# A change to a kernel

A Trainium2 kernel in Tile. Each change is traced through the code before it is run; then its result is given, and at the end why.

## The inputs

From the reference program:

~~~python
D_MODEL = 1024
BATCH = 1
SEQ = 256
DEPTH = 2
CHUNK = 64
Q_BLOCK = 128
EPS = 1e-6
MAX_OFFSET = 4096
HG_HEADS = 4
HG_DK = 128
HG_DV = 128
HG_WIDTH = HG_HEADS * HG_DV
MLA_HEADS = 8
MLA_NOPE = 64
MLA_ROPE = 32
MLA_V = 64
MLA_Q_LORA = 384
MLA_KV_LORA = 256
MLA_DQK = MLA_NOPE + MLA_ROPE
MLA_WIDTH = MLA_HEADS * MLA_V
ROPE_BASE = 10000.0
N_EXPERTS = 16
N_GROUPS = 4
EXPERTS_PER_GROUP = N_EXPERTS // N_GROUPS
TOPK_GROUPS = 1
TOP_K = 2
D_EXPERT = 512
IN_SIZES = (HG_HEADS * HG_DK,
            HG_HEADS * HG_DK,
            HG_HEADS * HG_DV,
            HG_WIDTH,
            MLA_Q_LORA,
            MLA_KV_LORA,
            MLA_ROPE,
            2 * D_MODEL)
IN_COLS = int(sum(IN_SIZES))
IN_SPLITS = tuple(int(v) for v in np.cumsum(IN_SIZES)[:-1])
GRID_W = 64
CTX_LEN = 256
N_MIXERS = 4
BLOCK = 128
WINDOW = 128
WIN_HEADS = 16
WIN_KV = 4
WIN_HD = 64
AX_HEADS = 8
AX_KV = 2
AX_HD = 128
ML_HEADS = 4
ML_DK = 128
ML_DV = 256
ML_CHUNK = 128
D_FF = 2816
def setup_inputs(seed=0):
    out = dict(first_inputs(seed))
    for name, value in second_inputs(seed + 1).items():
        if name != "x":
            out[name + "_2"] = value
    return out
def setup_inputs(seed=0):
    import zlib
    import numpy as np
    out = dict(_drawn_inputs(seed))
    spreads = {}
    factors = {'norm1_g': 3.889,
     'hg_lb_logits': 3.277,
     'hg_norm_g': 3.274,
     'q_norm_g': 3.676,
     'kv_norm_g': 5.863,
     'win_q_norm_2': 8.0,
     'win_k_norm_2': 8.0,
     'win_sink_2': 8.0}
    for name, (base, spread) in spreads.items():
        noise = np.random.default_rng([zlib.crc32(name.encode()), seed]).standard_normal(out[name].shape)
        drawn = base * np.exp(spread * noise) if base else spread * noise
        out[name] = jnp.asarray(drawn.astype(out[name].dtype))
    for name, factor in factors.items():
        out[name] = (out[name] * factor).astype(out[name].dtype)
    return out
~~~

## The kernel

This version passes the check below. Parts that the changes do not touch are left out, as marked.

~~~python
from contextlib import ExitStack, contextmanager, nullcontext
import numpy as np
import concourse.bass as bass
import concourse.tile as tile
from concourse import mybir
from concourse._compat import with_exitstack
F32 = mybir.dt.float32
F32R = mybir.dt.float32r
BF = mybir.dt.bfloat16
I32 = mybir.dt.int32
AF = mybir.ActivationFunctionType
OP = mybir.AluOpType
# ... lines 13 to 16 left out
KD = D // 128
EPS = 1e-6
NE = 16
SL = 64
# ... lines 21 to 35 left out
def _tables(which):
# ... lines 37 to 43 left out
        at = sum(x.shape[1] for x in parts)
# ... lines 45 to 58 left out
        same = p[:, None] // m == p[None, :] // m
# ... lines 60 to 63 left out
    put("slots", np.broadcast_to(1 + np.arange(SL), (128, SL)))
# ... lines 65 to 87 left out
def tile_kernel(ctx, tc, A, out, dbg=None, stop=None):
    nc = tc.nc
    uid = [0]
    def nm(p="t"):
        uid[0] += 1
        return f"{p}_{uid[0]}"
    def pool(name, bufs=1, space=None, es=ctx, side=None):
        kw = dict(name=name, bufs=bufs)
# ... lines 96 to 99 left out
        return es.enter_context(tc.tile_pool(reuse_waits="tile", **kw))
# ... lines 101 to 104 left out
    ring = pool("ring", bufs=6)
# ... lines 106 to 110 left out
    def early(n):
        p = tc.cur_priority
        tc.cur_priority = p - n
        yield
# ... lines 115 to 152 left out
        at = 0
# ... lines 154 to 233 left out
    for b, at, v in ((0, SLOTS - 1, 0), (1, SLOTS - 1, 1), (1, SLOTS + 15, 2)):
# ... lines 235 to 325 left out
    def gain(key, part, gname, goff, name, v=0, t=None, half=None):
# ... lines 327 to 330 left out
        ks = slice(4 * hs[0], 4 * hs[-1] + 4)
        V.scalar_tensor_tensor(t[:, ks], mods[key].t[:, v, 8 * part:8 * part + 8][:, ks], 1.0, colr(gname, goff, KD)[:, ks], op0=OP.add,
# ... lines 333 to 358 left out
    def norm_stats(x, pp, sp, also):
# ... lines 360 to 365 left out
        r = sp.tile([128, T], F32, name=nm("rs"), tag="rs", bufs=1)
# ... lines 367 to 371 left out
    def norm_split(x, gn, sh, pp, sp, w, hh=None, hl=None, before=None, late=None, r=None):
# ... lines 373 to 395 left out
        else:
# ... lines 397 to 404 left out
            r1 = sp.tile([128, T], F32, name=nm("r1"), tag="r1", bufs=1)
            r = sp.tile([128, T], F32, name=nm("rs"), tag="rs", bufs=1)
# ... lines 407 to 436 left out
        r, at = [], 0
# ... lines 438 to 472 left out
    def token_mix(l):
        key = (0, l)
        with ExitStack() as es:
# ... lines 476 to 482 left out
            bufs = {"t1": 6, "z": 6, "t2": 4, "ad": 1, "mk": 1, "at": 2, "st3": 2, "kpe": 1, "rq": 1, "tb": 1, "sm": 4}
            class SP:
                def tile(self, shape, dt, name=None, tag=None, bufs=None, bufs_=bufs):
                    tag = {"sq": "t1", "rs": "t1", "adas": "ad", "s2": "t2", "p": "t2", "pT": "t2", "adar": "sm"}.get(tag, tag)
                    return (sq_ if tag in mixing else sp_).tile(shape, dt, name=name, tag=tag, bufs=bufs_[tag])
# ... lines 488 to 491 left out
            class PP:
                def tile(self, shape, dt, name=None, tag=None):
                    return pp.tile(shape, dt, name=name, tag=tag, bufs={"ps": 1, "ad": 1, "mm": 3, "lv": 2, "o": 1}[tag])
# ... lines 495 to 511 left out
            def first_mods():
                del todo[:4]
                t = ctile([128, KD], name="gn1_0")
                for half in range(2):
# ... lines 516 to 518 left out
                    yield half, gain(key, 1, "norm1_g", 0, None, t=t, half=half)
# ... lines 520 to 631 left out
            def recur(s):
                r = R[s]
                po = P.tile([128, 2, T], F32, name=nm("o"), tag="o")
                for i in range(2):
                    for t in range(2):
# ... lines 637 to 644 left out
                        at = sp.tile([128, 128], F32, name=nm("at"), tag="at")
# ... lines 646 to 653 left out
                        yield
# ... lines 655 to 756 left out
            def attend():
                for hb in range(4):
# ... lines 759 to 778 left out
                    yield
# ... lines 780 to 873 left out
                    V.tensor_copy(gainp[32 * b:32 * b + 32, v].rearrange("p (i q) -> p i q", i=2),
                                  tp2[0:32, 0:64].rearrange("p (q v i b) -> p v b i q", q=4, v=2, i=2)[:, v, b])
            V.tensor_tensor(wrg, wrt, experts.gn[:, :, None].to_broadcast([128, KD, NE]), OP.mult)
            for k in range(KD):
                PE.matmul(lg[:, 64:64 + NE], mod(key, 3, k).to_broadcast([128, 128]), wrt[:, k], start=(k == 0), stop=(k == KD - 1), skip_group_check=True)
            S.copy(logit0, lg[:, 64:64 + NE])
            for n in range(4):
                ps = dense2(P, split_w(load_w(A["w_out"][l], 0, 8, 256 * n, 256), hlp, 8), mga, 8)
                for e in range(2):
                    k = 2 * n + e
                    V.scalar_tensor_tensor(xT[:, k], ps[:, e], mod(key, 2, k), xT[:, k], op0=OP.mult, op1=OP.add)
                    squares(k)
                    for t in range(2):
                        PE.matmul(lg[:, NE * t:NE * t + NE], xT[:, k, 128 * t:128 * t + 128], wrg[:, k], start=False, stop=(k == KD - 1), skip_group_check=True)
                ada(f"o{n}")
            S.copy(lgs, lg[:, 0:2 * NE].rearrange("p (t e) -> p t e", t=2))
        dump(f"x_tm{l}", xT)
        return experts
    class Experts:
        def __init__(self, l):
            self.l, self.es, self.n = l, ExitStack(), 0
            self.order = [(0, 0, i) for i in range(4)]
            for e in range(1, NE):
                self.order += [(e, 0, i) for i in range(4)] + [(e - 1, 1, i) for i in range(2)]
            self.order += [(NE - 1, 1, i) for i in range(2)]
            self.issued = 0
            self.wts = {}
            self.ext = pool(nm("ringx"), 4, es=self.es)
        def early(self):
            rings.insert(0, self.ext)
            self.ahead(1)
            rings.remove(self.ext)
        def turns(self, es):
            widen(es, 6)
            rings.extend([self.ext] * 4)
            es.callback(lambda: [rings.remove(self.ext) for _ in range(4)])
        def spare(self):
            n = len(rings)
            for p in range(len(self.order) - 6, len(self.order)):
                if rings[p % n] is ring:
                    last = [x % n for x in range(len(self.order) - 6, len(self.order))]
                    i = next(i for i in range(n) if i not in last and rings[i] is not ring)
                    rings[p % n], rings[i] = rings[i], rings[p % n]
        def ahead(self, n):
            l = self.l
            while n > 0 and self.order:
                e, j, i = self.order.pop(0)
                self.n += 1
                if j and e == NE - 1:
                    w = wtile(4, 512)
                    for h in range(2):
                        nc.sync.dma_start(w[:, 2 * h:2 * h + 2],
                                          A["w_down"][l, e][256 * h:256 * h + 256, 512 * i:512 * i + 512].rearrange("(p k) n -> p k n", k=2))
                else:
                    w = load_runs(A["w_down"][l, e], 256 * i, 2) if j else load_runs(A["w_up" if i % 2 else "w_gate"][l, e], 512 * (i // 2), 4)
                self.wts.setdefault((e, j), []).append(w)
                n -= 1
    def moe(l, experts):
        key = (0, l)
        with ExitStack() as es:
            es.enter_context(experts.es)
            wts = experts.wts
            experts.turns(es)
            mp = pool("moe", 1, es=es)
            sp = pool("moes", 2, es=es)
            pp = pool("moep", 1, PSUM, es)
            def ps_(tag="gu", shape=(128, 512)):
                return pp.tile(list(shape), F32, name=nm("ps"), tag=tag, bufs={"gu": 2, "t": 1, "y": 1, "yT": 1}[tag])
            class PP:
                def tile(self, shape, dt, name=None, tag=None):
                    return ps_("gu")
            P = PP()
            xps = ps_("yT", (128, KD, T)).rearrange("p (t a) b -> p t (a b)", t=2)
            for k in range(KD):
                for t in range(2):
                    PE.transpose(xps[:, t, 128 * k:128 * k + 128], xT[:, k, 128 * t:128 * t + 128], ident)
            rt = mp.tile([128, 4, 2, NE], F32, name="rt")
            sc_, bi, cmb, pos = (rt[:, i] for i in range(4))
            for t in range(2):
                V.scalar_tensor_tensor(sc_[:, t], lgs[:, t], rtok[:, t:t + 1], logit0, op0=OP.mult, op1=OP.add)
# ... lines 954 to 960 stand in the diff
            mx = mp.tile([128, 2, 2], F32, name="mx")
            b4 = bi.rearrange("p t (g e) -> p (t g) e", e=4)
            g4 = ws[:, 4].rearrange("p (t g) -> p t g", t=2)
            def ahead(m, v):
                n = m.shape[1]
                V.tensor_tensor(m, v[:, :, :, None].to_broadcast([128, n, 4, 4]), v[:, :, None, :].to_broadcast([128, n, 4, 4]), OP.is_ge)
            def ahead_low(m, v):
                n = m.shape[1]
                for i in range(1, 4):
                    V.tensor_tensor(m[:, :, i, 0:i], v[:, :, i:i + 1].to_broadcast([128, n, i]), v[:, :, 0:i], OP.is_gt)
            ahead(be, b4)
            V.tensor_tensor(pw6[:, :, 0:3], b4[:, :, 0:3], b4[:, :, 1:4], OP.add)
            V.tensor_tensor(pw6[:, :, 3:5], b4[:, :, 0:2], b4[:, :, 2:4], OP.add)
            V.tensor_tensor(pw6[:, :, 5:6], b4[:, :, 0:1], b4[:, :, 3:4], OP.add)
            ahead_low(be, b4)
            V.tensor_reduce(ws[:, 4], pw6, axis=AX.X, op=OP.max)
            wins = ws[:, 0:4].rearrange("p i n -> p (i n)").rearrange("p (n e) -> p n e", e=4)
            V.tensor_reduce(wins, be, axis=AX.X, op=OP.add)
            ahead(bg, g4)
            V.tensor_scalar(wins, wins, 2.5, None, op0=OP.is_gt)
            ahead_low(bg, g4)
            gw = ws[:, 5].rearrange("p (t g) -> p t g", t=2)
            V.tensor_reduce(gw, bg, axis=AX.X, op=OP.add)
            V.tensor_scalar(gw, gw, 3.5, None, op0=OP.is_gt)
            mkb = mp.tile([128, 2, NE], BF, name="mkb")
            V.tensor_tensor(mkb.rearrange("p t (g e) -> p (t g) e", e=4), wins, ws[:, 5][:, :, None].to_broadcast([128, 8, 4]), OP.mult)
            pc = ps_("t")
            PE.matmul(pc[:, 0:16], trib, mkb[:, 0], start=True, stop=True, skip_group_check=True)
            PE.matmul(pc[:, 16:32], onesb, mkb[:, 0], start=False, stop=False, skip_group_check=True)
            PE.matmul(pc[:, 16:32], trib, mkb[:, 1], start=False, stop=True, skip_group_check=True)
            PE.matmul(pc[:, 32:48], onesb, mkb[:, 0], start=False, stop=False, skip_group_check=True)
            PE.matmul(pc[:, 32:48], onesb, mkb[:, 1], start=False, stop=True, skip_group_check=True)
            cnt = mp.tile([1, NE], I32, name="cnt")
            V.tensor_copy(cnt, pc[0:1, 32:48])
            V.scalar_tensor_tensor(pos, pc[:, 0:32].rearrange("p (t e) -> p t e", t=2), 1.0, mkb, op0=OP.add, op1=OP.mult)
            V.tensor_tensor(cmb, mkb, sc_, OP.mult)
            V.tensor_reduce(mx[:, 0], cmb, axis=AX.X, op=OP.add)
            V.reciprocal(mx[:, 1], mx[:, 0])
            V.tensor_tensor(cmb, cmb, mx[:, 1][:, :, None].to_broadcast([128, 2, NE]), OP.mult)
            dump(f"cmb{l}", cmb)
            ht = [mp.tile([128, 2, D], F32R, name=f"ht{i}") for i in range(2)]
            slots = C("slots")
            def rows(g):
                for t in range(2):
                    sl = slice(512 * g, 512 * g + 512)
                    x_ = xps[:, t, sl].rearrange("p (c k) -> p k c", k=4)
                    h_, l_ = [x[:, t, sl].rearrange("p (k c) -> p k c", k=4) for x in ht]
                    S.activation(h_, x_, AF.Copy, scale=rtok[:, t:t + 1])
                    V.scalar_tensor_tensor(l_, x_, rtok[:, t:t + 1], h_.bitcast(F32), op0=OP.mult, op1=OP.subtract)
            rows(0)
            tc.keep_in_program_order(S.preload_act_table_set("silu_and_others"))
            def gained(dst, ps, k0, n):
                for i in range(n):
                    k = k0 + i
                    if k % 2:
                        S.activation(dst[:, k], ps[:, i], AF.Identity, scale=gainp[:, 0, k:k + 1], bias=gainp[:, 1, k:k + 1])
                    else:
                        V.tensor_scalar(dst[:, k], ps[:, i], gainp[:, 0, k:k + 1], gainp[:, 1, k:k + 1], op0=OP.mult, op1=OP.add)
            def gather(dst, cols_, ks):
                for k0 in ks:
                    ps = ps_("gu")
                    for k in range(k0, k0 + 2):
                        for t in range(2):
                            for i in range(2):
                                PE.matmul(ps[:, (k - k0) * T:(k - k0) * T + T], ht[i][:, t, 128 * k:128 * k + 128], cols_(t),
                                          start=(k == k0 and t == 0 and i == 0), stop=(t == 1 and i == 1), skip_group_check=True)
                    gained(dst, ps.rearrange("p (k n) -> p k n", n=T), k0, 2)
            def scatter_tab(pg, e, pt, w, n=2):
                pw = sp.tile([128, 2, n, 128 // n], F32, name=nm("pw"), tag="pw", bufs=1)
                ps = ps_("t")
                for t in range(2):
                    V.tensor_scalar(pw[:, t], pg(t).bitcast(F32)[:, None, :].to_broadcast([128, n, 128 // n]), cmb[:, t, e:e + 1], None, op0=OP.mult)
                    PE.transpose(ps[:, 128 * t:128 * t + 128], pw[:, t].rearrange("p a b -> p (a b)"), ident)
                j = sp.tile([128, T], BF, name=nm("jk"), tag="jk", bufs=1)
                S.activation(j, ps[:, :T], AF.Copy, accum_out=w)
                V.tensor_scalar(pt, ps[:, :T], 0.0, None, op0=OP.is_gt)
            def gate_up(ps, xg, off, wg, wu, ks=range(KD)):
                for k in ks:
                    PE.matmul(ps[0:64], xg[:, k, off:off + SL], wg[k // 4][:, k % 4], start=(k == 0), stop=(k == KD - 1), skip_group_check=True)
                    m = PE.matmul(ps[64:128], xg[:, k, off:off + SL], wu[k // 4][:, k % 4], start=(k == 0), stop=(k == KD - 1), skip_group_check=True)
                return m
            def gate_up_few(ps, xg, off, wg, wu, ks=range(KD)):
                for k in ks:
                    for i, w in enumerate((wg, wu)):
                        for c in range(2):
                            r = 64 * i + 32 * c
                            m = PE.matmul(ps[r:r + 32, 0:256], xg[:, k, off:off + SL // 2], w[k // 4][:, k % 4, 256 * c:256 * c + 256],
                                          start=(k == 0), stop=(k == KD - 1), skip_group_check=True)
                return m
            def swiglu(ps, tag):
                n = ps.shape[1]
                x_ = sp.tile([128, 512], F32, name=nm("gx"), tag=tag, bufs=1)[64:128, 0:n]
# ... lines 1053 to 1055 left out
            def turn(x_, he):
                pt = ps_("t")
                for j in range(4):
                    PE.transpose(pt[:, SL * j:SL * j + SL], x_[:, 256 * (j // 2):256 * (j // 2) + 256].rearrange("p (c k) -> p k c", k=2)[:, j % 2],
                                 ident[64:128, 64:128])
                V.tensor_copy(he, pt[:, :4 * SL].rearrange("p (j s) -> p j s", j=4))
            def turn_few(x_, he, pad=False):
                if pad:
                    V.memset(he[:, :, SL // 2:], 0.0)
                pt = ps_("t")
                for j in range(2):
                    PE.transpose(pt[:, SL * j:SL * j + SL], x_.rearrange("p (c k) -> p k c", k=2)[:, j], ident[64:128, 64:128])
                V.tensor_copy(he[:, :, 0:SL // 2].rearrange("p (c j) s -> p j c s", c=2),
                              pt[:, :2 * SL].rearrange("p (j c s) -> p j c s", j=2, c=2))
            def cut(e, j, h):
                wd = wts[e, 1]
                return wd[h][:, j] if e == NE - 1 else wd[j // 2][:, j % 2, 512 * h:512 * h + 512]
            def down_mm(py, he, e, js):
                for j in js:
                    PE.matmul(py[0:64], he[:, j], cut(e, j, 0), start=(j == 0), stop=(j == 3), skip_group_check=True)
                    m = PE.matmul(py[64:128], he[:, j], cut(e, j, 1), start=(j == 0), stop=(j == 3), skip_group_check=True)
                return m.ins
            def weighted(py, w, y):
                S.activation(y[0], py, AF.Copy, scale=w)
                V.scalar_tensor_tensor(y[1], py, w, y[0].bitcast(F32), op0=OP.mult, op1=OP.subtract)
            def down(he, e, w, y, tag):
                py = ps_(tag)
                m = down_mm(py, he, e, range(4))
                weighted(py, w, y)
                yield m
            def down_few(he, e, w, y, tag):
                py = ps_(tag)
                for j in range(4):
                    for g in range(4):
                        m = PE.matmul(py[32 * g:32 * g + 32, 0:256], he[:, j, 0:SL // 2], cut(e, j, g // 2)[:, 256 * (g % 2):256 * (g % 2) + 256],
                                      start=(j == 0), stop=(j == 3), skip_group_check=True)
                    if j == 1:
                        yield m.ins
                S.activation(y[0], py[:, 0:256], AF.Copy, scale=w)
                V.scalar_tensor_tensor(y[1], py[:, 0:256], w, y[0].bitcast(F32), op0=OP.mult, op1=OP.subtract)
                yield m.ins
            def run(steps):
                for _ in steps:
                    pass
            def scatter(y, pt):
                for i in range(2):
                    for k in range(4):
                        for h in range(2):
                            r = slice(64 * h, 64 * h + 64)
                            PE.matmul(yT[:, 4 * h + k], y[i][r, 128 * k:128 * k + 128], pt[r], start=False, stop=False, skip_group_check=True)
            def scatter_few(y, pt):
                for i in range(2):
                    for k in range(2):
                        for q in range(4):
                            r = slice(32 * q, 32 * q + 32)
                            PE.matmul(yT[:, 2 * q + k], y[i][r, 128 * k:128 * k + 128], pt[r], start=False, stop=False, skip_group_check=True)
            def beyond(e, w, level):
                at = SL if level == 1 else SL * level - SL // 2
                last = at + SL >= T
                if not last:
                    tc.mark_branch_hint_location(f"over{l}_{e}_{level}", "LikelyTaken", [mybir.EngineType.PE])
                po = sp.tile([128, 2], F32, name=nm("po"), tag="po", bufs=1)
                pg = sp.tile([128, 2, 2 * SL], F32R, name=nm("pg"), tag="pgo", bufs=1)
                for t in range(2):
                    V.tensor_scalar(po[:, t:t + 1], pos[:, t, e:e + 1], float(-at), None, op0=OP.add)
                    for h in range(2):
                        V.tensor_scalar(pg[:, t, SL * h:SL * h + SL], slots, po[:, t:t + 1], None, op0=OP.is_equal)
                xr = sp.tile([128, 512], F32, name=nm("xr"), tag="gxo", bufs=1)
                for h in range(2):
                    ps = ps_("t" if h else "gu")
                    for t in range(2):
                        for i in range(2):
                            PE.matmul(ps, pg[:, t], ht[i][:, t, 512 * h:512 * h + 512], start=(t == 0 and i == 0),
                                      stop=(t == 1 and i == 1), skip_group_check=True)
                    (S.copy if h else V.tensor_copy)(xr[64 * h:64 * h + 64], ps[64 * h:64 * h + 64])
                yield
                ps = ps_("t")
                for j in range(4):
                    PE.transpose(ps[:, 128 * j:128 * j + 128], xr[:, 128 * j:128 * j + 128], ident)
                xo = sp.tile([128, KD, SL], F32, name=nm("xo"), tag="xo", bufs=1)
                for h in range(2):
                    for j in range(4):
                        gained(xo, ps[:, 128 * j + SL * h:128 * j + SL * h + SL][:, None], 4 * h + j, 1)
                ptl = sp.tile([128, T], F32R, name=nm("pto"), tag="pto", bufs=1)
                wc = sp.tile([128, 2], F32, name=nm("wc"), tag="wc", bufs=1)
                n = 4 if level == 1 else 2
                scatter_tab(lambda t: pg[:, t, 0:128 // n], e, ptl, wc[:, 1:2], n)
                yield
                ps = ps_("gu")
# ... lines 1145 to 1155 stand in the diff
                        run(beyond(e, w, level + 1))
            tabs = {}
            he = {}
            y_ = [mp.tile([128, 512], F32R, name=f"y{i}") for i in range(2)]
            def place(i):
                if i >= 0:
                    scatter(y_, tabs[i][0])
# ... lines 1163 to 1176 stand in the diff
                rows(1)
            features(0, range(0, KD, 2))
            for e in range(NE):
                g, j = divmod(e, 4)
                if j == 0:
                    _, counts = nc.values_load_multi_w_load_instructions(cnt[0:1, e:e + 4], min_val=0, max_val=T)
                if e == 4 and l:
                    experts.spare()
                experts.ahead(6 * e + 14 - experts.n)
                if l and e == NE - 1:
                    for f in win_loads:
                        rings.remove(ring)
                        rings.insert(0, ring)
                        win_raw.append(f())
                tc.mark_branch_hint_location(f"over{l}_{e}", "LikelyTaken", [mybir.EngineType.PE])
                w = (wts[e, 0][0::2], wts[e, 0][1::2])
                ps = ps_("gu")
                m = gate_up(ps, xgs[g], SL * j, w[0], w[1])
                if e == 0:
                    yT = ps_("yT", (128, KD, T))
                    with tc.issue_after(m.ins):
                        for i in range(4):
                            zero = chunkb[64:128]
                            PE.matmul(yT[:, 2 * i:2 * i + 2].rearrange("p a (b c) -> p (a b) c", c=128), zero, zero[:, None, :].to_broadcast([64, 4, 128]),
                                      start=True, stop=False, skip_group_check=True)
                x_ = swiglu(ps, "gx")
                tabs[e] = (mp.tile([128, T], F32R, name=nm("PT"), tag="PT", bufs=3), sp.tile([128, 1], F32, name=nm("w2"), tag="w2", bufs=3))
                scatter_tab(lambda t: lists[g][:, t, SL * j:SL * j + SL], e, *tabs[e])
                he[e] = mp.tile([128, 4, SL], F32, name=nm("he"), tag="he", bufs=2)
                py = ps_("y") if e else None
# ... lines 1207 to 1212 stand in the diff
                    second((0,))
                    next(more)
                    second((1,))
                    next(more)
                    turn(x_, he[e])
# ... lines 1218 to 1234 stand in the diff
                def sq():
                    nsq[0] ^= 1
                    return sp.tile([128, 512], F32, name=nm("sq"), tag="gxo" if nsq[0] else "gx", bufs=1)[:, 0:T]
                st = Stats(P, sq, True)
            pt, w = tabs[NE - 1]
            if l:
                mark = sp.tile([128, 1], F32, name=nm("mark"), tag="wp")
                with tc.issue_after(S.copy(mark, he[NE - 1][:, 0, 0:1]).ins):
                    exp_ln_tables()
                for t in range(2):
                    x2 = sp.tile([128, D], BF, name=nm("x2"), tag="gxo" if t else "gx", bufs=1)
                    rs = sp.tile([128, 2], F32, name=nm("rs"), tag="wc" if t else "po", bufs=1)
                    S.activation(x2, win_raw[t], AF.Square, accum_out=rs[:, 0:1])
                    rstd_of(rs[:, 0:1], D, rs[:, 1:2])
                    V.tensor_scalar(win_raw[t], win_raw[t], rs[:, 1:2], None, op0=OP.mult)
            for h in range(2):
                fs = slice(256 * h, 256 * h + 256)
                py = ps_("t" if h else "y")[:, 0:256]
                for j in range(4):
                    for q in range(2):
                        PE.matmul(py[64 * q:64 * q + 64], he[NE - 1][:, j], cut(NE - 1, j, h)[:, 256 * q:256 * q + 256], start=(j == 0), stop=(j == 3),
                                  skip_group_check=True)
                ev = S.activation(y_[0][:, fs], py, AF.Copy, scale=w)
                V.scalar_tensor_tensor(y_[1][:, fs], py, w, y_[0][:, fs].bitcast(F32), op0=OP.mult, op1=OP.subtract)
                for i in range(2):
                    for k in range(2):
                        for q in range(2):
                            r = slice(64 * q, 64 * q + 64)
                            m = PE.matmul(yT[:, 4 * h + 2 * q + k], y_[i][r, fs][:, 128 * k:128 * k + 128], pt[r], start=False, stop=False,
                                          skip_group_check=True)
                for k in range(4 * h, 4 * h + 4):
                    V.scalar_tensor_tensor(xT[:, k], yT[:, k], mod(key, 5, k), xT[:, k], op0=OP.mult, op1=OP.add)
            if l == 0:
                with tc.issue_after(ev.ins):
                    exp_ln_tables()
            if l == 0:
                with tc.issue_after(m.ins):
                    for k in range(KD):
                        st.add(k)
        dump(f"x_moe{l}", xT)
    win_loads = [lambda t=t: load_w(A["ctx_2"][0], 128 * t, 1, 0, D)[:, 0] for t in range(2)]
    win_loads += [lambda c=c: load_w(A["win_w_qkv_2"][0], 0, 8, c, 256) for c in (1024, 1280)]
    win_raw = []
    def win_attention(l, key):
        with ExitStack() as es:
            hlp = hlp2[0]
            wp = pool("wbig", 1, es=es)
            cst2 = wp.tile([128, _TABLES["tables2"].shape[1]], F32, name="cst2")
            nc.scalar.dma_start(cst2, A["tables2"])
            def C(name):
                a, n = _CONST_PARTS[name]
                return cst2[:, a:a + n]
            bandb = wp.tile([128, 2, 128], BF, name="bandb")
            V.tensor_copy(bandb, C("band").rearrange("p (a b) -> p a b", a=2))
            sp = pool("wsm", 2, es=es)
            pp = pool("wps", 1, PSUM, es)
            class PP:
                def tile(self, shape, dt, name=None, tag=None):
                    tag = {"ad": "ps"}.get(tag, tag)
                    return pp.tile(shape, dt, name=name, tag=tag, bufs={"ps": 3, "mm": 4, "o": 1}[tag])
            P = PP()
            hh, hl, ch, cl = (wide(t) for t in ("hh", "hl", "ch", "cl"))
            kh, kl = [wp.tile([128, 4, 2, T], F32R, name=n) for n in ("kh", "kl")]
            class Blocks:
                def __init__(self, tag):
                    self.t = [sp.tile([128, 2, T], F32, name=nm(tag), tag=tag, bufs=4) for _ in range(4)]
                def __getitem__(self, at):
                    return self.t[at[1] // 2][:, at[1] % 2]
            p0 = tc.cur_priority
            tc.cur_priority = p0 - EARLY
            cx = win_raw[:2]
            gc = gain(key, 1, "norm_mix_2", 8 * l, "gc", v=1)
            for k in range(0, KD, 2):
                ps = P.tile([128, 2, T], F32, name=nm("ps"), tag="ps")
                for i in range(2):
                    for t in range(2):
                        turned = PE.transpose(ps[:, i, 128 * t:128 * t + 128], cx[t][:, 128 * (k + i):128 * (k + i) + 128], ident)
                w_ = sp.tile([128, 2, T], F32, name=nm("cw"), tag="pTw", bufs=4)
                for i in range(2):
                    if k % 4 < CE:
# ... lines 1315 to 1347 left out
            wx = Blocks("pw")
# ... lines 1349 to 1358 left out
            def head_norm(ps, gcol, turn):
# ... lines 1360 to 1363 left out
                yield
# ... lines 1365 to 1376 left out
                yield x
            qs = [x.rearrange("p (a b) t -> p a b t", b=2) for x in (ch, cl)]
            def keys(c, a):
                x = head_norm(dense2(P, wk, a, 8), wnorm[:, 1:2], c == 0)
                next(x)
                yield
                x_ = next(x)
# ... lines 1384 to 1389 left out
                yield
            def queries(i, w):
                g, s = divmod(i, 2)
                x = head_norm(dense2(P, w, h, 8), wnorm[:, 0:1], True)
                next(x)
                yield
                x_ = next(x)
# ... lines 1397 to 1401 left out
                yield
# ... lines 1403 to 1405 left out
            next(k1)
            evac(vt[:, 2:4], dense_tok(P, wv, ch, cl))
            next(k1)
            k0 = keys(0, h)
            next(k0)
            w = wq(0)
            evac(vt[:, 0:2], dense_tok(P, wv, hh, hl))
            next(k0)
# ... lines 1414 to 1419 left out
            def step(u):
# ... lines 1421 to 1425 left out
                sm = sp.tile([128, 16], F32, name=nm("smw"), tag="smw", bufs=4)
# ... lines 1427 to 1434 left out
                p_ = [sp.tile([128, 512], F32, name=nm("pw"), tag="pw", bufs=4) for _ in range(2)]
# ... lines 1436 to 1442 left out
                for e in range(2):
# ... lines 1444 to 1450 left out
                    pT.append(sp.tile([128, 4, 128], F32, name=nm("pTw"), tag="pTw", bufs=4))
# ... lines 1452 to 1462 left out
            for i in range(4):
                q.append(queries(i, w))
                next(q[i])
                if i < 3:
                    w = wq(i + 1)
                if i:
                    next(q[i - 1])
# ... lines 1470 to 1472 left out
            next(q[3])
# ... lines 1474 to 1485 left out
    def ffn_first(l):
        for j in range(2):
            yield load_w(A["ffn_w_up_2"][l], 0, 8, FF * j, 256)
    def conv_first():
        for j in (1, 2):
            yield load_w(A["sc_w_in_2"][0], 0, 8, 1024 * j, 256)
# ... lines 1492 to 1508 left out
    def short_conv(l, key):
        with ExitStack() as es:
# ... lines 1511 to 1513 left out
            class PP:
                def tile(self, shape, dt, name=None, tag=None):
                    tag = {"ad": "ps"}.get(tag, tag)
                    return pp.tile(shape, dt, name=name, tag=tag, bufs={"ps": 2, "mm": 6}[tag])
# ... lines 1518 to 1540 left out
    def conv_ffn(l, key):
        with ExitStack() as es:
            widen(es, 2)
            more = pool("fhl", 3, es=es)
            turns = [hlp2[0]] * 12 + [more] * 3
            class HL:
                def tile(self, *a, **kw):
                    turns.append(turns.pop(0))
                    return turns[-1].tile(*a, **kw)
# ... lines 1550 to 1552 left out
            class PP:
                def tile(self, shape, dt, name=None, tag=None):
                    tag = {"ad": "ps"}.get(tag, tag)
                    return pp.tile(shape, dt, name=name, tag=tag, bufs={"ps": 1, "mm": 3, "yT": 4}[tag])
# ... lines 1557 to 1710 left out
~~~

## The check

Each version is built for the chip and then run in the instruction-level simulator with its race detector on. The run must end, and the outputs must be finite and agree with the reference within bounds. A version can fail by a data race, a semaphore race, a deadlock, NaN or inf, wrong values, a read of memory that it has not written, or a refusal by the build. The simulator fills memory that was never written with NaN and refuses most reads of bytes that still belong to an earlier tile. Tile gives a tile its slot at its first write; tiles of one tag take their slots in the order in which the code first writes them, while other ready work may be reordered; a deadlock over slots is found when the kernel is built. The race detector takes semaphore waits and drains, with what follows from them, as order. Queue order serves between TensorE's matmuls and transposes, except in the row-tile case below; on another engine it does not order a compute instruction's write after an earlier compute instruction's read, whatever the distance. It also counts as data races, when nothing orders them, two engines on one PSUM bank and 32-partition quadrant, reads included; two matmuls from different row tiles of one tiling mode into one bank and quadrant; and two Pool instructions in which different Q7 cores both read or both write the same 16 partitions, the cores being counted from each operand's start partition. A wait on an engine's compute instruction covers its earlier compute instructions. Most reads of SBUF or PSUM bytes last written under another tensor's name are refused, padding included.

## Change 1, to the kernel above

~~~diff
--- before.py
+++ after.py
@@ -954,7 +954,7 @@
             V.tensor_scalar(sc_, sc_, CLAMP, None, op0=OP.max)
             sigmoid_(sc_, sc_)
             V.tensor_tensor(bi, sc_, rbias[:, None, :].to_broadcast([128, 2, NE]), OP.add)
-            be = sp.tile([128, 4, SL], F32, name=nm("be"), tag="heo", bufs=1).rearrange("p a b -> p (a b)")[:, 0:128].rearrange("p (n i j) -> p n i j", i=4, j=4)
+            be = sp.tile([128, 4, SL], F32, name=nm("be"), tag="pw", bufs=1).rearrange("p a b -> p (a b)")[:, 0:128].rearrange("p (n i j) -> p n i j", i=4, j=4)
             bg = mp.tile([128, 2, 4, 4], F32, name="bg")
             ws = mp.tile([128, 6, 8], F32, name="ws")
             pw6 = mp.tile([128, 8, 6], F32, name="pw6")
@@ -1145,11 +1145,12 @@
                 m = (gate_up_few if level == 1 else gate_up)(ps, xo, 0, w[0], w[1])
                 x_ = swiglu(ps[:, 0:256 if level == 1 else 512], "gxo")
                 yield m.ins
-                he = sp.tile([128, 4, SL], F32, name=nm("heo"), tag="heo", bufs=1)
+                he = sp.tile([128, 4, SL], F32, name=nm("heo"), tag="pw", bufs=1)
                 (turn_few if level == 1 else turn)(x_, he)
-                y = [sp.tile([128, 256], F32R, name=nm("yo"), tag=f"yo{i}", bufs=1) for i in range(2)] if level == 1 else y_
+                y = [sp.tile([128, 256], F32R, name=nm("yo"), tag=("pgo", "yo1")[i], bufs=1) for i in range(2)] if level == 1 else y_
                 for m in (down_few if level == 1 else down)(he, e, wc[:, 1:2], y, "gu"):
                     pass
+                yield m
                 (scatter_few if level == 1 else scatter)(y, ptl)
                 if not last:
                     with tc.If(counts[e % 4] > (at + SL // 2 if level == 1 else at + SL), label=f"over{l}_{e}_{level}"):
@@ -1163,14 +1164,15 @@
             lists = {}
             placed = [None]
             def places(g):
-                lists[g] = mp.tile([128, 2, 4 * SL], F32R, name=nm("PG"), tag="PG", bufs=1)
+                lists[g] = mp.tile([128, 2, 4 * SL], F32R, name=nm("PG"), tag="PG", bufs=2)
                 for t in range(2):
                     placed[0] = V.tensor_tensor(lists[g][:, t].rearrange("p (e s) -> p e s", s=SL), slots[:, None, :].to_broadcast([128, 4, SL]),
                                     pos[:, t, 4 * g:4 * g + 4, None].to_broadcast([128, 4, SL]), OP.is_equal).ins
             def features(g, ks):
-                if g not in xgs:
+                if ks and g not in xgs:
                     xgs[g] = mp.tile([128, KD, 4 * SL], F32, name=nm("xg"), tag="b8", bufs=2)
-                gather(xgs[g], lambda t: lists[g][:, t], ks)
+                if ks:
+                    gather(xgs[g], lambda t: lists[g][:, t], ks)
             xgs = {}
             places(0)
             with tc.issue_after(placed[0]):
@@ -1207,6 +1209,12 @@
                 def second(js):
                     if e:
                         down_mm(py, he[e - 1], e - 1, js)
+                fill = []
+                if g < 3 and j >= 2:
+                    if j == 2:
+                        places(g + 1)
+                        xgs[g + 1] = mp.tile([128, KD, 4 * SL], F32, name=nm("xg"), tag="b8", bufs=2)
+                    fill = [k for k in range(4 * j - 8, 4 * j - 4, 2)]
                 with tc.If(counts[j] > SL, label=f"over{l}_{e}") as longer:
                     more = beyond(e, w, 1)
                     place(e - 2)
@@ -1218,17 +1226,17 @@
                     second((2,))
                     next(more)
                     second((3,))
+                    features(g + 1, fill[:1])
+                    next(more)
+                    features(g + 1, fill[1:])
                     run(more)
                 with longer.Else():
                     place(e - 2)
                     turn(x_, he[e])
                     second(range(4))
+                    features(g + 1, fill)
                 if e:
                     weighted(py, tabs[e - 1][1], y_)
-                if g < 3 and j >= 2:
-                    if j == 2:
-                        places(g + 1)
-                    features(g + 1, range(4 * j - 8, 4 * j - 4, 2))
             place(NE - 2)
             if l == 0:
                 nsq = [0]
~~~

### Trace

1. The diff, hunk by hunk.
 - `be` moves from tag "heo" to tag "pw" in `sp`, bufs=1.
 - In `beyond`, `he` moves from "heo" to "pw". The level-1 pair `y` moves from ("yo0", "yo1") to ("pgo", "yo1"). A `yield m` is added between the down product and the scatter.
 - `PG` goes from one buffer to two in `mp`. `features` becomes a no-op for an empty `ks`.
 - `places(g + 1)` and the `mp.tile` of `xgs[g + 1]` (tag "b8", bufs=2) now stand before the `tc.If`, with a list `fill`.
 - `features` runs in both branches, split in two in the If branch around an extra `next(more)`. The old call after `weighted` is gone.

2. Shapes in "pw". `pw` is [128, 2, n, 128 // n], so 256 fp32 or 1024 bytes for n of 2 or 4. `be` is [128, 4, 64], also 1024 bytes, and so is `he`. The slot does not grow. `be` uses elements 0:128 as (8, 4, 4). `ahead(be, b4)` writes all 128, `ahead_low` rewrites part, and the reduce into `wins` is the last reader. The first `pw` comes in `scatter_tab` of expert 0, far later. The release of `be` needs only that reduce, which waits on nothing under "pw".

3. Does `he` under "pw" overlap a live `pw`? At level 1 `scatter_tab` writes `pw`, two transposes per table read it, then comes a yield, then `gate_up_few` and `swiglu`, then the first write of `he` in `turn_few`. The pieces that the caller puts between the yields are `second`, `turn`, and `features`; none takes "pw". `down_few` reads `he[:, j, 0:SL // 2]` for j of 0 to 3. `turn_few` writes `he[:, :, 0:SL // 2]` through (c j) = 4 planes, so every byte read was written under that name. Level 2 takes its `pw` only after level 1's down product. The next expert's main `scatter_tab` stands after the whole If block. The chain of owners is linear.

4. Does `y[0]` under "pgo" collide with `pg`? `pg` is [128, 2, 128] F32R, 256 elements; `y[0]` is [128, 256] F32R, the same. `pg` has two readers: the gather matmuls and `scatter_tab(lambda t: pg[:, t, 0:128 // n], ...)`. Both precede the second yield, and `y[0]` is first written in `down_few`'s activation. The readers of `y[0]` are the `y[1]` subtract and `scatter_few`. The next "pgo" writer is level 2's `pg`, created by `run(beyond(e, w, level + 1))` after the scatter. No reader of an old owner stands after a new owner's first write, so neither a stale read nor a slot cycle results.

5. Count of `next` calls. Level 1 now has four yields: after `xr`, after `scatter_tab`, after `swiglu`, after the down product. The If branch calls `next` after `second((0,))`, after `second((1,))`, after `second((2,))` and after the first `features`: four. None meets StopIteration, and `run(more)` issues `scatter_few` and the nested If. At deeper levels `run` drains everything. The yielded `m` is a raw `.ins`; no caller uses the value.

6. Space. Gone: "heo" at 1024 bytes and "yo0" at 1024 bytes. Added: a second `PG` of 2 × 256 × 4 = 2048 bytes. The net is 2048 − 2048 = 0 bytes per partition, and both pools live for the same `with` block.

7. Indices of `fill`. With j=2, `range(0, 4, 2)` gives [0, 2]; with j=3, `range(4, 8, 2)` gives [4, 6]. The gather covers k0..k0+1, so all eight k are filled by the end of e = 4g+3. For j<2 or g=3, `fill` is empty and `features` touches nothing, so `g + 1 = 4` is never looked up. The first call, `features(0, range(0, KD, 2))`, has a truthy range and creates `xgs[0]`. In the If branch k=0 goes before the fourth `next` and k=2 after; in Else both go together. Either branch leaves the same four k written, so the next group's `gate_up` meets no NaN.

8. A tile first written inside a branch: can `xgs[g + 1]` lose its slot or differ by branch? Its `tile()` stands before the If and both branches write it. `he[e]` and `py` are used the same way: created before the If, written by `turn` and `down_mm` in each branch, read after. The write waits for `xgs[g - 1]`, "b8" having two slots. At e=6 (g=1, j=2) that is `xgs[0]`, last read by `gate_up` of e=3. Nothing inside the branch or later is needed for that release.

9. Can `places(g + 1)` deadlock? `lists[g]` is still read at j=3 by `scatter_tab`, after the If at j=2. The matmuls in that If need `lists[g + 1]`, so one slot would make a cycle through the block. With two slots `lists[2]` at e=6 needs only `lists[0]`, whose last reader is `scatter_tab` of e=3. The cycle is absent. `lists[1]` takes the free second slot at e=2.

10. PSUM inside the branches. Tags are gu 2, t 1, y 1 and yT 4 banks: 8 in all. Order of "gu" in the If branch: `xr` half 0, `gate_up_few`, feature k=0, `down_few`, feature k=2. Each is evacuated by instructions written before the next but one is taken: `swiglu` before the third yield, `gained` in `gather`, the activation and subtract in `down_few`. The main `ps` for e is read by `swiglu` before the If. `py` in "y" stays unread across `features`, but in its own bank, so the first-matmul clearing of has-written bits, which the PSUM page of the Trainium skill limits to the bank and quadrants written, does not reach it. `yT` keeps its banks likewise.

11. Row tiles. `scatter_few` sends row block q to `yT[:, 2 * q + k]`, which is bank q (two k of 1 KiB each); `scatter` sends half h to banks 2h and 2h+1. Two row tiles of one mode never share a bank. The inserted feature matmuls take all 128 rows and write "gu" only.

12. `y_` lifetimes. `place(e - 2)` reads `y_` at the head of each branch, a level-2 `beyond` may write and scatter it, and `weighted` writes it after the If. Moving `features` does not touch `y_`. The feature operands `ht` and `gainp` are complete earlier: `rows(1)` precedes `features(0, ...)`, and `gainp` is filled in `token_mix`.

13. Weighing. The riskiest new access is the write of `xgs[g + 1]` from `lists[g + 1]` inside the If while `lists[g]` still has a reader at j=3; `bufs=2` on "PG" closes it, and the bytes are paid by the two dropped tags. The shared "pw" and "pgo" slots have linear lifetimes. A few lines of `swiglu` and of the set-up are left out and bear little on this. The forecast is that the version builds, runs to its end and agrees with the reference.

Verdict before the run: it passes the check (chance of passing: 85 in 100).

### Result

The version passed the check.

## Why change 1 passed

A near version deadlocked:

~~~text
DeadlockException: Deadlock detected!
Tile PG_734_4550 (needed by I-4551, InstTensorTensor from kernel.py::1169) is waiting for a slot of tag 'PG' of pool 'moe' (bufs=1); all of that tag's slots are held by PG_535_3403.
Tile w_812_5091 (needed by I-5092, InstDMACopy from kernel.py::133) is waiting for a slot of tag 'w' of pool 'ringx_531' (bufs=6); all of that tag's slots are held by w_547_3508, w_548_3510, w_549_3512, w_550_3514, w_632_3997, w_633_3999.
Tile w_903_5715 (needed by I-5716, InstDMACopy from kernel.py::133) is waiting for a slot of tag 'w' of pool 'ringx_413' (bufs=4); all of that tag's slots are held by w_634_4001, w_635_4003, w_636_4005, w_637_4007.
[cut]
~~~

From that version to this one:

~~~diff
--- before.py
+++ after.py
@@ -955,5 +955,5 @@
             sigmoid_(sc_, sc_)
             V.tensor_tensor(bi, sc_, rbias[:, None, :].to_broadcast([128, 2, NE]), OP.add)
-            be = sp.tile([128, 4, SL], F32, name=nm("be"), tag="heo", bufs=1).rearrange("p a b -> p (a b)")[:, 0:128].rearrange("p (n i j) -> p n i j", i=4, j=4)
+            be = sp.tile([128, 4, SL], F32, name=nm("be"), tag="pw", bufs=1).rearrange("p a b -> p (a b)")[:, 0:128].rearrange("p (n i j) -> p n i j", i=4, j=4)
             bg = mp.tile([128, 2, 4, 4], F32, name="bg")
             ws = mp.tile([128, 6, 8], F32, name="ws")
@@ -1146,7 +1146,7 @@
                 x_ = swiglu(ps[:, 0:256 if level == 1 else 512], "gxo")
                 yield m.ins
-                he = sp.tile([128, 4, SL], F32, name=nm("heo"), tag="heo", bufs=1)
+                he = sp.tile([128, 4, SL], F32, name=nm("heo"), tag="pw", bufs=1)
                 (turn_few if level == 1 else turn)(x_, he)
-                y = [sp.tile([128, 256], F32R, name=nm("yo"), tag=f"yo{i}", bufs=1) for i in range(2)] if level == 1 else y_
+                y = [sp.tile([128, 256], F32R, name=nm("yo"), tag=("pgo", "yo1")[i], bufs=1) for i in range(2)] if level == 1 else y_
                 for m in (down_few if level == 1 else down)(he, e, wc[:, 1:2], y, "gu"):
                     pass
@@ -1165,5 +1165,5 @@
             placed = [None]
             def places(g):
-                lists[g] = mp.tile([128, 2, 4 * SL], F32R, name=nm("PG"), tag="PG", bufs=1)
+                lists[g] = mp.tile([128, 2, 4 * SL], F32R, name=nm("PG"), tag="PG", bufs=2)
                 for t in range(2):
                     placed[0] = V.tensor_tensor(lists[g][:, t].rearrange("p (e s) -> p e s", s=SL), slots[:, None, :].to_broadcast([128, 4, SL]),
~~~

The easiest place to break was `places(g + 1)`, now called at j == 2 before the `tc.If`. `features(g + 1, fill[:1])` and `features(g + 1, fill)` make the matmuls in both branches read `lists[g + 1]`. `lists[g]` still has a reader: `scatter_tab(lambda t: lists[g][:, t, SL * j:SL * j + SL], ...)` at j == 3. That reader cannot go ahead of the branch block. It is the `V.tensor_scalar` that writes a tile of tag "pw", and `scatter_tab` in `beyond` takes the same one-slot tag inside the If branch; tiles of one tag are first written in code order.

With one "PG" slot the block waits for `lists[g + 1]`, that waits for the release of `lists[g]`, and the release waits for work behind the block. The near version's message shows this: `PG_734_4550` waits with `(bufs=1)`, held by `PG_535_3403`, likely `lists[1]` and `lists[0]`. The `w` waits in the rings are likely consequences. `bufs=2` lets `lists[1]` take the free slot, and `lists[2]` at e = 6 needs only `lists[0]`, last read at e = 3.

The starting kernel also had one slot, but its feature matmuls stood after the block. The j == 3 `scatter_tab` could be scheduled ahead of them. The rules on slots and tag order come from the check's text; the held slot comes from the message.

On a chip. No chip run of this version is shown, and a pass in the simulator leaves that open.

The trace in hindsight. The forecast was right. Step 9 decided it: it names the one-slot cycle and the release that two slots allow. It left out the "pw" tag order that keeps the j == 3 reader behind the block.

Step 11 is false in "Two row tiles of one mode never share a bank". `scatter` writes `yT[:, 2]` and `yT[:, 3]`, bank 1, from rows 0 to 63; the last expert's loop writes them from rows 64 to 127 (h = 0, q = 1). The rewrite of `y_` must wait for the down matmuls into `py`, which stand behind `place(NE - 2)` in the code, and that likely orders the two.

The pass settles, for the simulator, the shared slots of steps 3 and 4 and the space of step 6. Step 13 admits that lines of `swiglu` are left out.

To carry over. When the consumers of a rotating tile move inside a conditional block, check whether the tile's predecessor in the same tag has a reader after the block, and whether a shared one-slot tag keeps that reader there; if both hold, one slot deadlocks at build.
